# A change to a kernel

A Trainium2 kernel in raw Bass. Each change is traced through the code before it is run; then its result is given, and at the end why.

## The inputs

From the reference program:

~~~python
D_MODEL = 1024
BATCH = 1
SEQ = 512
DEPTH = 1
DEC_BATCH = 1
DEC_SEQ = 1024
PAST_LEN = 128
MIX_DIM = D_MODEL
POOL_WINDOWS = (2, 4, 8, 16)
N_POOL_GROUPS = len(POOL_WINDOWS)
POOL_DIM = MIX_DIM // 2
POOL_GROUP_DIM = POOL_DIM // N_POOL_GROUPS
N_HEADS = 8
QK_NOPE_DIM = 64
QK_ROPE_DIM = 32
V_HEAD_DIM = 64
ATTN_DIM = N_HEADS * V_HEAD_DIM
Q_LORA_RANK = 384
KV_LORA_RANK = 256
ROPE_THETA = 10000.0
Q_BLOCK = 128
IN_PROJ_DIM = POOL_DIM + Q_LORA_RANK + KV_LORA_RANK + QK_ROPE_DIM
N_EXPERTS = 16
CAPACITY_FACTOR = 2
FFN_HIDDEN = 512
LN_EPS = 1e-5
RMS_EPS = 1e-6
DEEPNORM_ALPHA = (2.0 * DEPTH) ** 0.25
DEEPNORM_BETA = (8.0 * DEPTH) ** -0.25
kernel_name = "hybrid_pool_mla_expert_choice_encoder"
_drawn_inputs = setup_inputs
def setup_inputs(seed: int = 0) -> dict:
    key = jax.random.key(seed)
    ks = jax.random.split(key, 24)
    f32 = jnp.float32
    L = DEPTH
    def nrm(k, shape, scale):
        return jax.random.normal(k, shape, f32) * scale
    return {
        "x_prompt": jax.random.normal(ks[0], (BATCH, SEQ, D_MODEL), f32),
        "x_sample": jax.random.normal(ks[1], (DEC_BATCH, DEC_SEQ, D_MODEL), f32),
        "ln_in_g": 1.0 + nrm(ks[2], (D_MODEL,), 0.02),
        "ln_in_b": nrm(ks[3], (D_MODEL,), 0.02),
        "w_in": nrm(ks[4], (L, D_MODEL, IN_PROJ_DIM), D_MODEL ** -0.5),
        "w_pool": nrm(ks[5], (L, N_POOL_GROUPS, POOL_GROUP_DIM, POOL_GROUP_DIM), POOL_GROUP_DIM ** -0.5),
        "pool_scale": 1.0 + nrm(ks[6], (L, POOL_DIM), 0.1),
        "q_norm_g": 1.0 + nrm(ks[7], (L, Q_LORA_RANK), 0.02),
        "w_uq": nrm(ks[8], (L, Q_LORA_RANK, N_HEADS * (QK_NOPE_DIM + QK_ROPE_DIM)), Q_LORA_RANK ** -0.5),
        "kv_norm_g": 1.0 + nrm(ks[9], (L, KV_LORA_RANK), 0.02),
        "w_ukv": nrm(ks[10], (L, KV_LORA_RANK, N_HEADS * (QK_NOPE_DIM + V_HEAD_DIM)), KV_LORA_RANK ** -0.5),
        "w_o": nrm(ks[11], (L, MIX_DIM, D_MODEL), MIX_DIM ** -0.5 * DEEPNORM_BETA),
        "ln1_g": 1.0 + nrm(ks[12], (L, D_MODEL), 0.02),
        "ln1_b": nrm(ks[13], (L, D_MODEL), 0.02),
        "w_router": nrm(ks[14], (L, D_MODEL, N_EXPERTS), D_MODEL ** -0.5),
        "w_gate": nrm(ks[15], (L, N_EXPERTS, D_MODEL, FFN_HIDDEN), D_MODEL ** -0.5),
        "w_up": nrm(ks[16], (L, N_EXPERTS, D_MODEL, FFN_HIDDEN), D_MODEL ** -0.5),
        "w_down": nrm(ks[17], (L, N_EXPERTS, FFN_HIDDEN, D_MODEL), FFN_HIDDEN ** -0.5 * DEEPNORM_BETA),
        "ln2_g": 1.0 + nrm(ks[18], (L, D_MODEL), 0.02),
        "ln2_b": nrm(ks[19], (L, D_MODEL), 0.02),
    }
def setup_inputs(seed=0):
    import zlib
    import numpy as np
    out = dict(_drawn_inputs(seed))
    spreads = {}
    factors = {'ln_in_b': 2.879,
     'q_norm_g': 8.0,
     'kv_norm_g': 8.0,
     'ln2_g': 24.351,
     'ln2_b': 23.88,
     'pool_scale': 4.472,
     'ln1_g': 2.677,
     'ln1_b': 3.73}
    for name, (base, spread) in spreads.items():
        noise = np.random.default_rng([zlib.crc32(name.encode()), seed]).standard_normal(out[name].shape)
        drawn = base * np.exp(spread * noise) if base else spread * noise
        out[name] = __import__('jax').numpy.asarray(drawn.astype(out[name].dtype))
    for name, factor in factors.items():
        out[name] = (out[name] * factor).astype(out[name].dtype)
    return out
~~~

## The kernel

This version passes the check below. Parts that the changes do not touch are left out, as marked.

~~~python
from contextlib import ExitStack
import concourse.bass as bass
from concourse import mybir
import numpy as np
F32, F32R, U32, I32 = mybir.dt.float32, mybir.dt.float32r, mybir.dt.uint32, mybir.dt.int32
ALU, ACT, AX = mybir.AluOpType, mybir.ActivationFunctionType, mybir.AxisListType
P = 128
D = 1024
S_SAMPLE, S_PROMPT = 1024, 512
T = S_SAMPLE + S_PROMPT
N_TILES = T // P
SAMPLE_TILES = S_SAMPLE // P
POOL_WINDOWS = (2, 4, 8, 16)
POOL_DIM, GROUP = 512, 128
N_HEADS, NOPE, ROPE, V_DIM = 8, 64, 32, 64
# ... lines 16 to 18 left out
N_EXPERTS, FFN = 16, 512
CAP_SAMPLE, CAP_PROMPT = 2 * S_SAMPLE // N_EXPERTS, 2 * S_PROMPT // N_EXPERTS
# ... lines 21 to 28 left out
    def sb(self, name, shape, dt=F32):
        return self.ctx.enter_context(self.nc.sbuf_tensor(name, shape, dt))
# ... lines 31 to 53 left out
def phase_project(nc, ident, dram):
    with ExitStack() as ctx:
# ... lines 56 to 84 left out
        ps_u = [m.ps(f"ps_u{b}") for b in range(2)]
# ... lines 86 to 97 left out
        u_done, u_copied, u_stored = m.sem("a_u_done"), m.sem("a_u_copied"), m.sem("a_u_stored")
# ... lines 99 to 139 left out
            def step(i, rows_of_tile, last=False):
                for b in range(2):
                    j = 2 * i + b
                    if not (last and b == 1):
                        for s in range(2):
                            sp.wait_ge(x_centred, 2 * j + s + 1)
                            load_x(rows_of_tile(2 * j + 2 + s), s)
                    for s in range(2):
                        sp.wait_ge(x0_done, 2 * j + s + 1)
                        sp.dma_start(dram["x0"][bass.ds((2 * j + s) * P, P), :], x0[:, s, :]).then_inc(x0_stored[s], 16)
                    cols = bass.ds(j * 2 * P, 2 * P)
                    sp.wait_ge(u_copied, 2 * j + 2)
                    sp.dma_start(dram["uT"].rearrange("(g p) t -> p g t", p=P)[:, :, cols], uT[:, :, :]).then_inc(u_stored, 16)
                    sp.wait_ge(latT_scaled, 4 * j + 4)
                    sp.dma_start(dram["qT"].rearrange("(g p) t -> p g t", p=P)[:, :, cols], qT[:, :, :]).then_inc(q_stored, 16)
                    sp.dma_start(dram["kvT"].rearrange("(g p) t -> p g t", p=P)[:, :, cols], kvT[:, :, :]).then_inc(kv_stored, 16)
                    sp.wait_ge(kr_copied, 2 * j + 2)
                    sp.dma_start(dram["krT"][:, cols], krT[:, :]).then_inc(kr_stored, 16)
                    for s in range(2):
                        sp.wait_ge(v_copied, 2 * j + s + 1)
                        sp.dma_start(dram["v"][bass.ds((2 * j + s) * P, P), :], v_out[:, s, :]).then_inc(v_stored[s], 16)
# ... lines 161 to 194 left out
            def step(i, last=False):
                for b in range(2):
                    j = 2 * i + b
                    more = not (last and b == 1)
                    if more:
                        reciprocal_std(j + 1, 0)
                        reciprocal_std(j + 1, 1)
                    latent_rms(j, 0)
                    if more:
                        add_bias(j + 1, 0)
                        add_bias(j + 1, 1)
                    latent_rms(j, 1)
# ... lines 207 to 210 left out
        def _(act):
            def round_x0T(j, s, slot):
                for h in range(2):
                    act.wait_ge(tr_done, 2 * (2 * j + s) + h + 1)
                    act.activation(x0T_hi[slot][:, 4 * h:4 * h + 4, s * P:(s + 1) * P],
                                   ps_tr[h][:, :].rearrange("p (k t) -> p k t", t=P), ACT.Copy).then_inc(tr_hi_done, 1)
            for c in range(KD + KVT_):
                act.wait_ge(w_loaded[c % RING], 16 * (c // RING + 1))
                if c < KD:
                    act.activation(w_hi[:, c, :], w_raw[:, c % RING, :], ACT.Copy).then_inc(w_hi_done, 1)
                else:
                    act.activation(wv_hi[:, c - KD, :], w_raw[:, c % RING, 0:512], ACT.Copy).then_inc(w_hi_done, 1)
# ... lines 223 to 233 left out
            def copy_u(j, h):
                act.wait_ge(u_done, 2 * j + h + 1)
                act.wait_ge(u_stored, 16 * j)
                act.activation(uT[:, 2 * h:2 * h + 2, :], ps_u[h][:, :].rearrange("p (g t) -> p g t", g=2),
                               ACT.Copy).then_inc(u_copied, 1)
            def copy_latT(j, s):
                act.wait_ge(latT_scaled, 2 * (2 * j + s) + 2)
                act.activation(kvT_hi[:, s, :, :], kvT[:, :, s * P:(s + 1) * P], ACT.Copy).then_inc(kv_hi_done, 1)
                act.wait_ge(kr_stored, 16 * j)
                act.activation(krT[:, s * P:(s + 1) * P], ps_qr[:, Q_RANK:Q_RANK + P], ACT.Copy).then_inc(kr_copied, 1)
            def copy_v(j, s):
                act.wait_ge(v_done, 2 * j + s + 1)
                act.wait_ge(v_stored[s], 16 * j)
                act.activation(v_out[:, s, :], ps_lat[s][:, :], ACT.Copy).then_inc(v_copied, 1)
            def step(i, last=False):
                for b in range(2):
                    j = 2 * i + b
                    for s in range(2):
                        square(j, s)
                        copy_u(j, s)
                        copy_latT(j, s)
                        if not (last and b == 1):
                            round_x0T(j + 1, s, 1 - b)
                    for s in range(2):
                        copy_v(j, s)
# ... lines 259 to 262 left out
        def _(dve):
# ... lines 264 to 282 left out
            def rest_x0T(j, s, slot):
                for h in range(2):
                    dve.wait_ge(tr_hi_done, 2 * (2 * j + s) + h + 1)
                    hi = x0T_hi[slot][:, 4 * h:4 * h + 4, s * P:(s + 1) * P]
# ... lines 287 to 337 left out
            def step(i, positions, last=False):
                for b in range(2):
                    j = 2 * i + b
                    more = not (last and b == 1)
                    if more:
                        statistics(j + 1, 0)
                        statistics(j + 1, 1)
                        normalise(j + 1, 0)
                    scale_latents(j, 0, positions + 2 * b)
                    if more:
                        normalise(j + 1, 1)
                    for s in range(2):
                        if s:
                            scale_latents(j, 1, positions + 2 * b + 1)
                        scale_latT(j, s)
                        if more:
                            rest_x0T(j + 1, s, 1 - b)
# ... lines 355 to 358 left out
        def _(pe):
# ... lines 360 to 384 left out
            def pool_inputs(j, h, slot):
# ... lines 386 to 392 left out
                last.then_inc(u_done, 1)
# ... lines 394 to 417 left out
            def step(i, last=False):
                for b in range(2):
                    j = 2 * i + b
                    more = not (last and b == 1)
                    pe.wait_ge(tr_lo_done, 4 * j + 4)
                    pool_inputs(j, 0, b)
                    transpose_latents(j, 0)
                    if more:
                        transpose_x0(j + 1, 0)
                    latents(j, 1, b)
                    pool_inputs(j, 1, b)
                    transpose_latents(j, 1)
                    if more:
                        transpose_x0(j + 1, 1)
                    for s in range(2):
                        values(j, s)
                    if more:
                        latents(j + 1, 0, 1 - b)
# ... lines 436 to 438 left out
def phase_attention(nc, ident, dram):
    with ExitStack() as ctx:
# ... lines 441 to 512 left out
        def piece_views(n, part):
            _, hi, lo, k, c = pieces[n]
# ... lines 515 to 525 left out
        def _(sp):
# ... lines 527 to 546 left out
            def step(i, last=False):
                if not last:
                    at = [sp.snap((i + 1) * 2 * size) for size in (QK, 1, V_DIM)]
                    sp.wait_ge(v_lo_done, i + 1)
                    sp.wait_ge(w_lo_done, 2 * i + 2)
                    load_weights(*at[0:2])
                    load_v(at[2])
                for b in range(BLOCKS):
                    head, blk = b // 3, b % 3
                    first = POOL_DIM + (2 * i + head) * V_DIM
                    rows = bass.ds(first if last else sp.snap(first), V_DIM)
                    sp.wait_ge(o_scaled, UNITS * i + 2 * b + 2)
                    sp.dma_start(dram["mixT"][rows, blk * BLK:(blk + 1) * BLK], o_out[:, b % 2, :]).then_inc(o_stored[b % 2], 16)
# ... lines 560 to 565 left out
        def _(pool):
# ... lines 567 to 569 left out
            for start, n in ((0, S_SAMPLE), (S_SAMPLE, S_PROMPT)):
# ... lines 571 to 575 left out
                for g, window in enumerate(POOL_WINDOWS):
# ... lines 577 to 583 left out
                    src, dst, other = u_in, sum_a, sum_b
# ... lines 585 to 587 left out
                    while size < window:
                        src, dst, other = dst, other, dst
                        half = size // 2
                        lo, hi = reach + half, width - (reach - 1) - half
                        pool.wait_ge(window_step, steps)
                        pool.tensor_tensor(dst[:, lo:hi], src[:, lo - half:hi - half], src[:, lo + half:hi + half], ALU.add).then_inc(window_step, 1)
# ... lines 594 to 605 left out
        def _(act):
            def round_weights(i):
                act.wait_ge(wk_loaded, 32 * (i + 1))
                act.wait_ge(k_done, 3 * i)
                act.activation(wk_hi[:, :, :], wk_raw[:, :, :, :].rearrange("p t h c -> p t (h c)"), ACT.Copy).then_inc(w_hi_done, 1)
                act.wait_ge(wq_widened, 4 * (i + 1))
                act.wait_ge(q_done, BLOCKS * i)
                act.activation(wq_hi[:, :, :, :], wq_wide[:, :, :, :], ACT.Copy).then_inc(w_hi_done, 1)
            round_weights(0)
            def round_pieces(first, after):
                for n in range(first, after):
                    act.wait_ge(lat_loaded[n % RING], 16 * (n // RING + 1))
                    for out, src, _ in piece_views(n, "hi"):
                        act.activation(out, src, ACT.Copy).then_inc(lat_hi_done, 1)
            def shift_rope(i, b):
                act.wait_ge(q_rotated, BLOCKS * i + b + 1)
                act.wait_ge(q_added, BLOCKS * i + b)
                act.activation(q_moved[:, :], q_work[ROPE:2 * ROPE, :], ACT.Copy).then_inc(q_shifted, 1)
            def round_q(i, b):
# ... lines 625 to 627 left out
                act.activation(q_hi[:, b % 2, :], q_work[:, :], ACT.Copy).then_inc(q_hi_done, 1)
            def round_probsT(i, n):
                unit = unit_of[n]
                for h in range(2):
                    act.wait_ge(o_done, UNITS * i + max(unit - 1, 0))
                    act.wait_ge(t_done, HALVES * i + 2 * n + h + 1)
                    act.activation(pT_hi[unit % 2][half_place(n, h)], ps_t[h][:, :].rearrange("p (k t) -> p k t", t=P),
                                   ACT.Copy).then_inc(t_hi_done, 1)
# ... lines 636 to 644 left out
            def copy_low(i, unit):
                act.wait_ge(o_done, UNITS * i + unit + 1)
                act.wait_ge(o_added, UNITS * i + unit)
                act.activation(o_low[:, :], ps_o[V_DIM:P, 0:2 * P], ACT.Copy).then_inc(o_low_copied, 1)
            def round_keys(i, blocks=range(3)):
                for blk in blocks:
                    act.wait_ge(k_done, 3 * i + blk + 1)
                    for head in range(2):
                        act.activation(k_hi[NOPE:P, head, blk * BLK:(blk + 1) * BLK],
                                       ps_k[blk][head * NOPE:(head + 1) * NOPE, :], ACT.Copy).then_inc(k_hi_done, 1)
            def round_v(i):
                act.wait_ge(v_loaded, 16 * (i + 1))
                act.wait_ge(o_done, UNITS * i)
                act.activation(v_parts[:, :, :, 0, :], v_raw[:, :, :, :], ACT.Copy).then_inc(v_hi_done, 1)
# ... lines 659 to 694 left out
        def _(dve):
            def widen_weights(i):
# ... lines 697 to 699 left out
                for dst, src, size in ((0, NOPE, ROPE), (ROPE, NOPE + half, half), (ROPE + half, NOPE, half), (2 * ROPE, 0, NOPE)):
                    nc.vector.tensor_copy(wq_wide[:, :, :, dst:dst + size], wq_raw[:, :, :, src:src + size]).then_inc(wq_widened, 1)
# ... lines 702 to 710 left out
            def rest_pieces(first, after):
                for n in range(first, after):
                    for x, (out, src, hi) in enumerate(piece_views(n, "lo")):
                        dve.wait_ge(lat_hi_done, splits_before[n] + x + 1)
                        nc.vector.tensor_tensor(out, src, hi, ALU.subtract).then_inc(lat_lo_done, 1)
# ... lines 716 to 802 left out
        def _(pe):
# ... lines 804 to 867 left out
            def step(i, last=False):
                for n in range(STEPS):
                    ahead = next_block(i, n, last)
                    scores(i, n)
                    if n:
                        transpose_probs(i, n - 1)
                    else:
                        pe.wait_ge(lat_lo_done, splits_before[-1])
                    if ahead and n == first_step[steps[n][0]]:
                        query_block(*ahead)
                    for unit, part in output_parts(n):
                        outputs(i, unit, part)
                transpose_probs(i, STEPS - 1)
                if not last:
                    key_block(i + 1, 0)
                    key_block(i + 1, 1)
                outputs(i, UNITS - 2)
                if not last:
                    key_block(i + 1, 2)
                outputs(i, UNITS - 1)
            with pe.Fori(0, PAIRS - 1) as i:
                step(i)
            step(PAIRS - 1, last=True)
class ExpertWeights:
# ... lines 892 to 894 left out
    def __init__(self, m, dram):
        self.dram = dram
        self.raw = m.sb("w_raw", [P, self.N_CHUNKS, self.CHUNK])
        self.hi = [m.sb(f"w_hi{c}", [P, self.CHUNK], F32R) for c in range(self.EARLY)]
# ... lines 899 to 901 left out
    def load(self, sp, e, c):
        if c in self.DOWN:
            rows = slice((c - 4) * 2 * P, (c - 3) * 2 * P)
            src = self.dram["w_down"][bass.ds(e, 1), rows, :].rearrange("e (k p) d -> p (e k) d", p=P)
            dst = self.raw[:, c, :].rearrange("p (k d) -> p k d", d=D)
        else:
            w = self.dram["w_gate" if c in self.GATE else "w_up"]
            cols = slice(c // 2 * self.HALF, (c // 2 + 1) * self.HALF)
            src = w[bass.ds(e, 1), :, cols].rearrange("e (k p) f -> p (e k) f", p=P)
            dst = self.raw[:, c, :].rearrange("p (k f) -> p k f", f=self.HALF)
        sp.dma_start(dst, src).then_inc(self.loaded[c], 16)
def phase_mix(nc, ident, dram, route, experts):
    with ExitStack() as ctx:
        m = Scope(nc, ctx)
        w_raw = experts.raw[:, :, :].rearrange("p c (h d) -> p (c h) d", d=D)
        w_hi = [experts.hi[k // 2][:, k % 2 * D:(k % 2 + 1) * D] for k in range(KD)]
        w_lo = [experts.lo[k // 2][:, k % 2 * D:(k % 2 + 1) * D] for k in range(KD)]
# ... lines 919 to 922 left out
        x0, x1, acc = m.sb("x0_again", [P, 2, D]), m.sb("x1", [P, 2, D]), m.sb("acc_out", [P, 2, D])
        ln_g, ln_b = m.sb("ln1_g_all", [P, D]), m.sb("ln1_b_all", [P, D])
# ... lines 925 to 927 left out
        w_router = m.sb("w_router", [P, KD, N_EXPERTS])
        logitsT, neg_max, e_logits = m.sb("logitsT", [N_EXPERTS, P]), m.sb("router_neg_max", [P, 1]), m.sb("e_logits", [P, N_EXPERTS])
        e_sum, e_inv = m.sb("e_sum", [P, 1]), m.sb("e_inv", [P, 1])
        SAMPLE_ROWS, PROMPT_ROWS, ROWS = slice(0, N_EXPERTS), slice(32, 32 + N_EXPERTS), 32 + N_EXPERTS
        affinity = m.sb("affinity", [P, ROWS])
        affT = m.sb("affT_sample", [N_EXPERTS, S_SAMPLE])
        left = [m.sb(f"topk_left{s}", [ROWS, S_SAMPLE]) for s in range(2)]
        value, index, index_f = m.sb("topk_value", [ROWS, P]), m.sb("topk_index", [ROWS, P], U32), m.sb("topk_index_f", [ROWS, P])
        ps_mix = [m.ps(f"ps_mix{s}", (P, D)) for s in range(2)]
# ... lines 937 to 963 left out
        def steps(eng, step):
            for s in range(2):
                step(s)
            with eng.Fori(1, N_TILES // 2 - 1) as i:
# ... lines 968 to 971 left out
        def has(s, lag):
            return not isinstance(s, int) or lag <= s < N_TILES + lag
        def rows_of(t):
            return PROMPT_ROWS if isinstance(t, int) and t >= SAMPLE_TILES else SAMPLE_ROWS
        @block.sync
        def _(sp):
# ... lines 978 to 997 left out
            def step(s, slot=None):
                slot = s % 2 if slot is None else slot
                if not isinstance(s, int) or s + 2 < N_TILES:
                    sp.wait_ge(mix_lo_done, s + 1)
                    sp.wait_ge(pool_done, s + 1)
                    load_mix(s + 2, slot)
                if not isinstance(s, int) or 0 < s < N_TILES - 1:
                    sp.wait_ge(summed, s)
                    load_x0(s + 1, 1 - slot)
                if isinstance(s, int) and s == N_TILES - 1:
                    sp.wait_ge(w_lo_done, KD)
                    for c in range(experts.N_CHUNKS):
                        experts.load(sp, 0, c)
                if has(s, 1):
                    t = s - 1
                    sp.wait_ge(x1_done, s)
                    sp.dma_start(dram["x1"][bass.ds(t * P, P), :], x1[:, 1 - slot, :]).then_inc(x1_stored[1 - slot], 16)
                    sp.wait_ge(acc_done, s)
                    sp.dma_start(dram["acc"][bass.ds(t * P, P), :], acc[:, 1 - slot, :]).then_inc(acc_stored[1 - slot], 16)
# ... lines 1017 to 1021 left out
        def _(pool):
# ... lines 1023 to 1030 left out
            def step(s, slot=None):
                slot = s % 2 if slot is None else slot
                if not has(s, 0):
                    return
                pool.wait_ge(stats_done, s + 1)
                pool.tensor_tensor(rstd[:, slot:slot + 1], moments[:, slot, 1:2], eps[:, :], ALU.add).then_inc(eps_added, 1)
                pool.wait_ge(eps_added, s + 1)
                pool.tensor_tensor(rstd[:, slot:slot + 1], rstd[:, slot:slot + 1], half_neg[:, :], ALU.pow).then_inc(rstd_done, 1)
                pool.wait_ge(scaled, s + 1)
                pool.tensor_tensor(x1[:, slot, :], x1[:, slot, :], ln_b[:, :], ALU.add).then_inc(x1_done, 1)
            steps(pool, step)
            for c in range(experts.EARLY):
                pool.wait_ge(experts.hi_done, c + 1)
                pool.tensor_tensor(experts.lo[c][:, :], experts.raw[:, c, :], f32(experts.hi[c][:, :]), ALU.subtract).then_inc(experts.lo_done, 1)
        @block.scalar
        def _(act):
            def round_attention(s, slot):
                act.wait_ge(mix_loaded[slot], 16 * ((s - slot) // 2 + 1) if isinstance(s, int) else 8 * (s - slot) + 16)
                if not isinstance(s, int) or s >= 2:
                    act.wait_ge(wo_done, s - 1)
                act.activation(mix_hi[:, slot, 4:8, :], mix_raw[:, slot, :, :], ACT.Copy).then_inc(mix_hi_done, 1)
            def round_pool(s, slot):
                act.wait_ge(pool_done, s + 1)
                act.activation(mix_hi[:, slot, 0:4, :], ps_t[0][:, :].rearrange("p (k t) -> p k t", t=P), ACT.Copy).then_inc(pool_hi_done, 1)
            round_attention(0, 0)
            for n, k in enumerate(K_ORDER):
                act.wait_ge(w_loaded[n], 16)
                act.activation(w_hi[k], w_raw[:, n, :], ACT.Copy).then_inc(w_hi_done, 1)
                if n == 1:
                    round_pool(0, 0)
            def step(s, slot=None):
                slot = s % 2 if slot is None else slot
                if has(s, 2):
                    act.wait_ge(logits_done, s - 1)
                    act.activation(logitsT[:, :], ps_r[0:N_EXPERTS, 0:P], ACT.Copy).then_inc(logits_copied, 1)
                if has(s, -1) and not (isinstance(s, int) and s + 1 >= N_TILES):
                    round_attention(s + 1, 1 - slot)
                    round_pool(s + 1, 1 - slot)
                if has(s, 1):
                    if not isinstance(s, int) or s >= 3:
                        act.wait_ge(acc_stored[1 - slot], 16 * ((s - 1) // 2) if isinstance(s, int) else 8 * (s - 1 - (1 - slot)))
                    act.wait_ge(x1_done, s)
                    act.activation(acc[:, 1 - slot, :], x1[:, 1 - slot, :], ACT.Copy, scale=ALPHA).then_inc(acc_done, 1)
                if has(s, 2):
                    act.wait_ge(r_max_done, s - 1)
                    act.activation(e_logits[:, :], ps_a[:, 0:N_EXPERTS], ACT.Exp, bias=neg_max[:, :],
                                   accum_out=e_sum[:, :]).then_inc(r_exp_done, 1)
                if has(s, 1):
                    for h in range(2):
                        if has(s, 2):
                            act.wait_ge(logits_done, s - 1)
                        act.wait_ge(t_done, 2 * (s - 1) + h + 1)
                        act.activation(x1T[:, 4 * h:4 * h + 4, :], ps_t[h][:, :].rearrange("p (k t) -> p k t", t=P),
                                       ACT.Copy).then_inc(t_copied, 1)
            steps(act, step)
            act.wait_ge(wo_done, N_TILES)
            for c in range(experts.EARLY):
                act.wait_ge(experts.loaded[c], 16)
                act.activation(experts.hi[c][:, :], experts.raw[:, c, :], ACT.Copy).then_inc(experts.hi_done, 1)
        @block.vector
        def _(dve):
# ... lines 1092 to 1110 left out
            def topk_round(r, rows, size, first=False, replace=(None, None)):
                nonlocal now, buffer, n_steps
                if not first:
# ... lines 1114 to 1127 left out
            def early_topk(s, part):
                if isinstance(s, int) and s in EARLY_TOPK:
                    if part == 0 and s == N_TILES - 2:
                        dve.wait_ge(aff_copied, SAMPLE_TILES)
                    for _ in range(EARLY_TOPK[s][part]):
                        r = next(sample_rounds)
                        topk_round(r, SAMPLE_ROWS, S_SAMPLE, first=r == 0, replace=(SAMPLE_ROWS, S_SAMPLE))
            def step(s, slot=None):
                slot = s % 2 if slot is None else slot
                if has(s, -1) and not (isinstance(s, int) and s + 1 >= N_TILES):
# ... lines 1138 to 1140 left out
                if has(s, 2):
                    dve.wait_ge(logits_turned, s - 1)
                    dve.wait_ge(r_exp_done, s - 2)
                    nc.vector.tensor_reduce(neg_max[:, :], ps_a[:, 0:N_EXPERTS], op=ALU.max, axis=AX.X, negate=True).then_inc(r_max_done, 1)
# ... lines 1145 to 1150 left out
                if has(s, 0):
                    if not isinstance(s, int) or s >= 2:
                        dve.wait_ge(t_done, 2 * (s - 1))
                        dve.wait_ge(acc_done, s - 1)
                        dve.wait_ge(x1_stored[slot], 16 * (s // 2) if isinstance(s, int) else 8 * (s - slot))
                    dve.wait_ge(x0_loaded[slot], 16 * (s // 2 + 1) if isinstance(s, int) else 8 * (s - slot) + 16)
# ... lines 1157 to 1162 left out
                    if not isinstance(s, int) or s >= 2:
# ... lines 1164 to 1206 left out
        def _(pe):
            def pool_product(s, slot):
                pe.wait_ge(d_loaded[slot], 16 * ((s - slot) // 2 + 1) if isinstance(s, int) else 8 * (s - slot) + 16)
# ... lines 1210 to 1212 left out
            def output_slices(s, slot, order):
                for n in order:
                    k = K_ORDER[n]
                    if isinstance(s, int) and s == 0:
# ... lines 1217 to 1224 left out
            def step(s, slot=None):
                slot = s % 2 if slot is None else slot
                if has(s, 0):
                    pe.wait_ge(mix_lo_done, s + 1)
                    if not isinstance(s, int) or s >= 2:
# ... lines 1230 to 1233 left out
                if has(s, 2):
                    pe.wait_ge(t_copied, 2 * (s - 1))
                    for k in range(KD):
                        last = nc.tensor.matmul(ps_r[0:N_EXPERTS, 0:P], w_router[:, k, :], x1T[:, k, :], start=k == 0, stop=k == KD - 1)
                    last.then_inc(logits_done, 1)
                if has(s, -1) and not (isinstance(s, int) and s + 1 >= N_TILES):
# ... lines 1240 to 1247 left out
                if has(s, 2):
                    nc.tensor.transpose(ps_a[:, 0:N_EXPERTS], logitsT[:, :], ident[0:N_EXPERTS, 0:N_EXPERTS]).then_inc(logits_turned, 1)
                if has(s, 0):
                    output_slices(s, slot, range(7, KD)).then_inc(wo_done, 1)
                if isinstance(s, int) and s == 1:
                    pe.wait_ge(ln_loaded, 48)
                if has(s, 1):
                    pe.wait_ge(x1_done, s)
                    for h in range(2):
                        if not isinstance(s, int) or s >= 2:
                            pe.wait_ge(t_copied, 2 * (s - 1))
                        if h == 0 and not (isinstance(s, int) and s + 1 >= N_TILES):
                            pe.wait_ge(pool_lo_done, s + 2)
                        for k in range(4):
                            last = nc.tensor.transpose(ps_t[h][:, k * P:(k + 1) * P],
                                                       x1[:, 1 - slot, (4 * h + k) * P:(4 * h + k + 1) * P], ident[:, :])
                        last.then_inc(t_done, 1)
                if has(s, 2):
                    pe.wait_ge(r_aff_done, s - 1)
                    rows = slice(0, rows_of(s - 2).stop)
                    nc.tensor.transpose(ps_a[rows, P:2 * P], affinity[:, rows], ident[:, :]).then_inc(aff_turned, 1)
            steps(pe, step)
            pe.wait_ge(topk_step, TOPK_STEPS)
            for x, source in enumerate((index_f, value)):
                last = nc.tensor.transpose(ps_r[:, x * ROWS:(x + 1) * ROWS], source[:, :], ident[0:ROWS, 0:ROWS])
            last.then_inc(lists_turned, 1)
class OutputNorm:
    SLOTS = 4
    TURNS, SAMPLE_TURNS = N_TILES // SLOTS, SAMPLE_TILES // SLOTS
    def __init__(self, nc, m, dram, experts):
        self.nc, self.dram = nc, dram
        rows = experts.raw[:, :, :].rearrange("p c (h d) -> p (c h) d", d=D)
# ... lines 1280 to 1294 left out
    def load_and_store(self, sp):
        def step(i, dst, first_row, last=False):
            for b in range(self.SLOTS):
                t = self.SLOTS * i + b
                if not last:
                    sp.wait_ge(self.centred, t + 1)
                    self.load(sp, i + 1, b)
                sp.wait_ge(self.y_done, t + 1)
                sp.dma_start(dst[bass.ds(t * P - first_row, P), :], self.y[b]).then_inc(self.stored[b], 16)
        with sp.Fori(0, self.SAMPLE_TURNS) as i:
# ... lines 1305 to 1312 left out
    def deviations_and_sum(self, pool):
# ... lines 1314 to 1318 left out
        def step(i, last=False):
            for b in range(self.SLOTS):
                t = self.SLOTS * i + b
                if not (last and b == self.SLOTS - 1):
                    reciprocal_std(t + 1, (b + 1) % self.SLOTS)
                pool.wait_ge(self.scaled, t + 1)
                pool.tensor_tensor(self.y[b], self.y[b], self.ln_b, ALU.add).then_inc(self.y_done, 1)
# ... lines 1326 to 1328 left out
        with pool.Fori(0, self.TURNS - 1) as i:
            step(i)
        step(self.TURNS - 1, last=True)
    def centre(self, act):
        with act.Fori(0, self.TURNS) as i:
            for b in range(self.SLOTS):
# ... lines 1335 to 1337 left out
                act.activation(self.minus_mean[:, at], self.moments[:, b, 0:1], ACT.Copy, scale=-1.0).then_inc(self.mean_negated, 1)
                act.wait_ge(self.mean_negated, t + 1)
                act.wait_ge(self.rstd_done, t + 1)
                act.activation(self.bias[:, at], self.minus_mean[:, at], ACT.Copy, scale=self.rstd[:, at]).then_inc(self.bias_done, 1)
# ... lines 1342 to 1344 left out
    def statistics_and_product(self, dve):
# ... lines 1346 to 1354 left out
        def step(i, last=False):
            for b in range(self.SLOTS):
                t = self.SLOTS * i + b
                if b < self.SLOTS - 1:
                    statistics(i, b + 1)
                elif not last:
                    statistics(i + 1, 0)
                dve.wait_ge(self.centred, t + 1)
                nc.vector.tensor_tensor(self.y[b], self.y[b], self.ln_g, ALU.mult).then_inc(self.scaled, 1)
        statistics(0, 0)
        dve.wait_ge(self.g_loaded, 16)
        with dve.Fori(0, self.TURNS - 1) as i:
            step(i)
        step(self.TURNS - 1, last=True)
def phase_experts(nc, ident, dram, route, experts):
    with ExitStack() as ctx:
        m = Scope(nc, ctx)
        CS, CP = CAP_SAMPLE, CAP_PROMPT
        N = CS + CP
        FT = FFN // P
        CHUNK, HALF, N_CHUNKS = experts.CHUNK, experts.HALF, experts.N_CHUNKS
        GATE, UP, DOWN = experts.GATE, experts.UP, experts.DOWN
# ... lines 1377 to 1383 stand in the diff
        hT = m.sb("hT_hi_lo", [P, FT, 2 * N], F32R)
        y_s, y_p, y_p_rest = m.sb("y_sample_rows", [CS, D]), m.sb("y_prompt_rows", [CP, D]), m.sb("y_prompt_rest", [CP, D])
        gather_at = [m.sb(f"gather_at{q}", [P, 1], U32) for q in range(2)]
        scatter_at = [m.sb(f"scatter_at{q}", [P, 1], U32) for q in range(2)]
        gate_now = [m.sb(f"gate_now{q}", [P, 1]) for q in range(2)]
        carrier, zero = m.sb("d_wait_carrier", [P, 1]), m.sb("d_zero", [P, 1])
# ... lines 1390 to 1396 stand in the diff
        scattered = [m.sem(f"d_scattered{q}") for q in range(2)]
        index_copied, lists_copied, zeroed, carried = m.sem("d_index_copied"), m.sem("d_lists_copied"), m.sem("d_zeroed"), m.sem("d_carried")
        x_turned, x_hi_done, x_lo_done = m.sem("d_x_turned"), m.sem("d_x_hi_done"), m.sem("d_x_lo_done")
        g_done, u_done, g2_copied, u2_copied, g_added, u_added = (
            m.sem("d_" + x) for x in ("g_done", "u_done", "g2_copied", "u2_copied", "g_added", "u_added"))
        silu_done, h_done, h_hi_done, h_lo_done = (m.sem("d_" + x) for x in ("silu_done", "h_done", "h_hi_done", "h_lo_done"))
        ys_done, yp_done, ys_scaled, yp_rest_scaled, yp_scaled = (
# ... lines 1404 to 1407 left out
        def _(sp):
            for q in range(2):
                sp.wait_ge(gathered[q], 16)
            with sp.Fori(0, N_EXPERTS - 1) as e:
# ... lines 1412 to 1414 left out
            sp.wait_ge(lo_done, N_CHUNKS * N_EXPERTS)
            norm.load_constants(sp)
            sp.wait_ge(scattered[0], 16 * N_EXPERTS)
            for b in range(norm.SLOTS):
                norm.load(sp, 0, b)
            sp.wait_ge(scattered[1], 16 * N_EXPERTS)
            norm.load_and_store(sp)
        @block.gpsimd
        def _(pool):
# ... lines 1424 to 1427 left out
                    pool.tensor_copy(gather_at[q][:, :], route["token"][q][:, bass.ds(e, 1)]).then_inc(index_copied, 1)
            def gather(q, rows):
                n = rows.shape[0]
                pool.indirect_dma_start(rows[:, :], None, dram["x1"],
                                        bass.IndirectOffsetOnAxis(ap=gather_at[q][0:n, 0:1], axis=0)).then_inc(gathered[q], 16)
            def scatter_add(q, rows):
                n = rows.shape[0]
# ... lines 1435 to 1445 stand in the diff
                for q in range(2):
                    pool.wait_ge(gathered[q], 16 * e)
                pool_carrier()
                copy_index(e)
                pool.wait_ge(carried, carriers + 1)
                pool.wait_ge(index_copied, 2 * e + 2)
# ... lines 1452 to 1458 stand in the diff
                pool.wait_ge(yp_scaled, e)
                for q in range(2):
                    pool.wait_ge(scattered[q], 16 * e)
                pool_carrier()
                for q in range(2):
                    pool.tensor_copy(scatter_at[q][:, :], route["token"][q][:, bass.ds(e, 1)]).then_inc(lists_copied, 1)
                    pool.tensor_copy(gate_now[q][:, :], route["gate"][q][:, bass.ds(e, 1)]).then_inc(lists_copied, 1)
# ... lines 1466 to 1476 left out
            def step(e):
                copy_lists(e, 5 * e + 2)
                gather_rows(e + 2, 5 * e + 3)
                scatter_rows(e, 5 * e + 5)
            with pool.Fori(0, N_EXPERTS - 2) as e:
                step(e)
            before = 5 * (N_EXPERTS - 2) + 2
            for e in range(N_EXPERTS - 2, N_EXPERTS):
# ... lines 1485 to 1489 left out
        def _(act):
            def split(e, c, reuse=True):
                act.wait_ge(loaded[c], 16 * e + 16)
                if reuse:
                    if c in GATE:
                        act.wait_ge(g_done, 4 * (e - 1) + c + 2)
                    elif c in UP:
                        act.wait_ge(u_done, 4 * (e - 1) + c + 1)
                    else:
                        act.wait_ge(first_down_used if c == DOWN[0] else yp_done, e)
                act.activation(w_hi[c][:, :], raw[:, c, :], ACT.Copy).then_inc(hi_done, 1)
# ... lines 1501 to 1507 stand in the diff
            for pair in range(4):
                round_x(0, pair)
            def step(e, first=False, last=False):
                for f in range(FT):
                    act.wait_ge(g_done, 4 * e + f + 1)
# ... lines 1513 to 1526 stand in the diff
                    round_x(e + 1, 1)
                    split(e + 1, 2)
                    round_x(e + 1, 2)
                    round_x(e + 1, 3)
                    split(e + 1, 3)
                act.wait_ge(lists_copied, 4 * e + 4)
                act.wait_ge(scattered[0], 16 * e)
                act.wait_ge(ys_done, e + 1)
                act.activation(y_s[:, :], ps_ys[:, :], ACT.Copy, scale=gate_now[0][:, :]).then_inc(ys_scaled, 1)
                act.wait_ge(yp_done, e + 1)
                act.activation(y_p_rest[:, :], ps_yp[CP:2 * CP, :], ACT.Copy, scale=gate_now[1][CP:2 * CP, :]).then_inc(yp_rest_scaled, 1)
            step(0, first=True)
            with act.Fori(1, N_EXPERTS - 1) as e:
                step(e)
            step(N_EXPERTS - 1, last=True)
            norm.centre(act)
        @block.vector
        def _(dve):
            def split(e, c):
                dve.wait_ge(hi_done, N_CHUNKS * e + c + 1)
                nc.vector.tensor_tensor(w_lo[c][:, :], raw[:, c, :], f32(w_hi[c][:, :]), ALU.subtract).then_inc(lo_done, 1)
            def rest_x(e, pair):
# ... lines 1549 to 1555 stand in the diff
                for cols, at in ((slice(0, CS), N + CP), (slice(CS, N), N)):
                    n = cols.stop - cols.start
                    nc.vector.tensor_tensor(hT[:, f, at:at + n], h[:, f % 2, cols], f32(hT[:, f, cols]),
# ... lines 1559 to 1574 stand in the diff
                    dve.wait_ge(u_added, 4 * e + f + 1)
                    nc.vector.tensor_tensor(h[:, f % 2, :], sg[:, f % 2, :], u[:, f % 2, :], ALU.mult).then_inc(h_done, 1)
                rest_h(e, FT - 1)
# ... lines 1578 to 1592 stand in the diff
        @block.tensor
        def _(pe):
            def turn_pair(e, pair):
# ... lines 1596 to 1607 stand in the diff
                    at = slice(k * HALF + f % 2 * P, k * HALF + (f % 2 + 1) * P)
                    if k == KD - 1:
                        nc.tensor.matmul(ps[:, 0:N], w_lo[chunk][:, at], xT[:, k, 0:N], start=False, stop=False)
                        last = nc.tensor.matmul(ps[:, 0:2 * N], w_hi[chunk][:, at], xT[:, k, :], start=False, stop=True)
                    else:
                        nc.tensor.matmul(ps[:, 0:2 * N], w_hi[chunk][:, at], xT[:, k, :], start=k == 0, stop=False)
                        nc.tensor.matmul(ps[:, 0:N], w_lo[chunk][:, at], xT[:, k, 0:N], start=False, stop=False)
                last.then_inc(done, 1)
            def gate_up(e):
                pe.wait_ge(x_lo_done, 4 * e + 4)
                for f in range(FT):
                    pe.wait_ge(lo_done, N_CHUNKS * e + GATE[f // 2] + 1)
                    pe.wait_ge(g_added, 4 * e + f)
# ... lines 1621 to 1623 left out
                    gate_or_up(ps_u, UP[f // 2], f, u_done)
            def down(e, last_expert=False):
                pe.wait_ge(ys_scaled, e)
                hi = slice(0, CS)
                for f in range(FT):
# ... lines 1629 to 1631 left out
                    for half in range(2):
                        cols = slice(half * 512, (half + 1) * 512)
                        wd = slice(f % 2 * D + half * 512, f % 2 * D + (half + 1) * 512)
                        last = three_passes(nc, ps_ys[:, cols], hT[:, f, hi], hT[:, f, N + CP:2 * N], w_hi[c][:, wd], w_lo[c][:, wd],
# ... lines 1636 to 1641 left out
                for f in range(FT):
                    for half in range(2):
                        cols = slice(half * 512, (half + 1) * 512)
                        wd = slice(f % 2 * D + half * 512, f % 2 * D + (half + 1) * 512)
                        c = DOWN[f // 2]
                        nc.tensor.matmul(ps_yp[:, cols], hT[:, f, CS:CS + 2 * CP], w_hi[c][:, wd], start=f == 0, stop=False)
                        last = nc.tensor.matmul(ps_yp[:, cols], hT[:, f, CS:CS + 2 * CP], w_lo[c][:, wd], start=False, stop=f == FT - 1)
# ... lines 1649 to 1651 left out
            for pair in range(4):
                turn_pair(0, pair)
            with pe.Fori(0, N_EXPERTS - 1) as e:
                gate_up(e)
                down(e)
            gate_up(N_EXPERTS - 1)
            down(N_EXPERTS - 1, last_expert=True)
# ... lines 1659 to 1676 left out
INPUTS = {
    "x_sample": (S_SAMPLE, D), "x_prompt": (S_PROMPT, D), "ln_in_g": (D,), "ln_in_b": (D,),
    "w_in": (D, IN_DIM), "w_pool": (4, GROUP, GROUP), "pool_scale": (POOL_DIM,), "q_norm_g": (Q_RANK,),
    "w_uq": (Q_RANK, N_HEADS * QK), "kv_norm_g": (KV_RANK,), "w_ukv": (KV_RANK, N_HEADS * (NOPE + V_DIM)),
    "w_o": (D, D), "ln1_g": (D,), "ln1_b": (D,), "w_router": (D, N_EXPERTS),
    "w_gate": (N_EXPERTS, D, FFN), "w_up": (N_EXPERTS, D, FFN), "w_down": (N_EXPERTS, FFN, D),
    "ln2_g": (D,), "ln2_b": (D,),
}
SCRATCH = {
    "x0": (T, D), "uT": (POOL_DIM, T), "qT": (Q_RANK, T), "kvT": (KV_RANK, T), "krT": (P, T), "v": (T, 512), "dT": (POOL_DIM, T),
    "mixT": (D, T), "x1": (T, D), "acc": (T, D),
}
def build(nc, phases="ABCD"):
# ... lines 1690 to 1696 left out
    dram["y_prompt"] = nc.dram_tensor("y_prompt", (S_PROMPT, D), F32, kind="ExternalOutput").ap()
    dram["y_sample"] = nc.dram_tensor("y_sample", (S_SAMPLE, D), F32, kind="ExternalOutput").ap()
    with ExitStack() as ctx:
        m = Scope(nc, ctx)
        ident = m.sb("ident", [P, P])
        ident_zero = m.sem("ident_zero")
        with nc.Block() as block:
            @block.gpsimd
            def _(pool):
                pool.memset(ident[:, :], 0.0).then_inc(ident_zero, 1)
                pool.wait_ge(ident_zero, 1)
                pool.affine_select(out=ident[:, :], in_=ident[:, :], compare_op=ALU.not_equal, fill=1.0, base=0,
                                   pattern=[[-1, P]], channel_multiplier=1).then_inc(ident_zero, 1)
        if "A" in phases:
            phase_project(nc, ident, dram)
        if "B" in phases:
            phase_attention(nc, ident, dram)
        route = {"token": [m.sb(f"route_token{q}", [P, N_EXPERTS], U32) for q in range(2)],
                 "gate": [m.sb(f"route_gate{q}", [P, N_EXPERTS]) for q in range(2)]}
        experts = ExpertWeights(m, dram)
        if "C" in phases:
            phase_mix(nc, ident, dram, route, experts)
        if "D" in phases:
            phase_experts(nc, ident, dram, route, experts)
def kernel(**inputs):
# ... lines 1722 to 1729 left out
    return out["y_prompt"].reshape(1, S_PROMPT, D), out["y_sample"].reshape(1, S_SAMPLE, D)
~~~

## The check

Each version is built for the chip and then run in the instruction-level simulator with its race detector on. The run must end, and the outputs must be finite and agree with the reference within bounds. A version can fail by a data race, a semaphore race, a deadlock, NaN or inf, wrong values, a read of memory that it has not written, or a refusal by the build. The simulator fills memory that was never written with NaN and refuses most reads of bytes that still belong to an earlier tile.

## Change 1, to the kernel above

~~~diff
--- before.py
+++ after.py
@@ -1377,7 +1377,7 @@
         raw, loaded = experts.raw, experts.loaded
         w_hi = experts.hi + [m.sb(f"w_hi{c}", [P, CHUNK], F32R) for c in range(experts.EARLY, N_CHUNKS)]
         w_lo = experts.lo + [m.sb(f"w_lo{c}", [P, CHUNK], F32R) for c in range(experts.EARLY, N_CHUNKS)]
-        x_rows, x_rows_p = m.sb("x_rows_sample", [CS, D]), m.sb("x_rows_prompt", [CP, D])
+        x_rows, x_rows_p = m.sb("x_rows_sample", [CS, D]), m.sb("x_rows_prompt", [P, D])
         xT = m.sb("xT_hi_lo", [P, KD, 2 * N], F32R)
         g2, u2, g, u = (m.sb(x, [P, 2, N]) for x in ("gate_rest", "up_rest", "gate", "up"))
         sg, h = m.sb("silu_gate", [P, 2, N]), m.sb("h", [P, 2, N])
@@ -1390,7 +1390,7 @@
         ps_g, ps_u = m.ps("ps_gate"), m.ps("ps_up")
         ps_x = [m.ps(f"ps_xT{b}") for b in range(2)]
         ps_ys, ps_yp = m.ps("ps_y_sample", (P, D)), m.ps("ps_y_prompt", (P, D))
-        ps_turn = [ps_x[pair % 2][:, :] for pair in range(4)]
+        ps_turn = [ps_x[pair % 2][:, :].rearrange("p (k t) -> p k t", t=2 * P) for pair in range(4)]
         hi_done, lo_done = experts.hi_done, experts.lo_done
         first_down_used = m.sem("d_first_down_used")
         gathered = [m.sem(f"d_gathered{q}") for q in range(2)]
@@ -1435,11 +1435,12 @@
                 pool.indirect_dma_start(dram["acc"], bass.IndirectOffsetOnAxis(ap=scatter_at[q][0:n, 0:1], axis=0),
                                         rows[:, :], None, compute_op=ALU.add).then_inc(scattered[q], 16)
             pool.memset(zero[:, :], 0.0).then_inc(zeroed, 1)
+            pool.memset(x_rows_p[:, :], 0.0).then_inc(zeroed, 1)
             copy_index(0)
-            pool.wait_ge(zeroed, 1)
+            pool.wait_ge(zeroed, 2)
             pool.wait_ge(index_copied, 2)
             gather(0, x_rows)
-            gather(1, x_rows_p)
+            gather(1, x_rows_p[0:CP, :])
             norm.fill(pool)
             def gather_rows(e, carriers):
                 pool.wait_ge(carried, carriers)
@@ -1452,7 +1453,7 @@
                 pool.wait_ge(x_turned, 4 * e)
                 pool_carrier()
                 gather(0, x_rows)
-                gather(1, x_rows_p)
+                gather(1, x_rows_p[0:CP, :])
             def copy_lists(e, carriers):
                 pool.wait_ge(carried, carriers)
                 pool.wait_ge(ys_scaled, e)
@@ -1501,7 +1502,7 @@
             def round_x(e, pair):
                 act.wait_ge(x_turned, 4 * e + pair + 1)
                 act.activation(xT[:, 2 * pair:2 * pair + 2, 0:N],
-                               ps_turn[pair][:, 0:2 * N].rearrange("p (k t) -> p k t", t=N), ACT.Copy).then_inc(x_hi_done, 1)
+                               ps_turn[pair][:, :, 0:N], ACT.Copy).then_inc(x_hi_done, 1)
             def round_h(e, f):
                 act.wait_ge(h_done, 4 * e + f + 1)
                 act.activation(hT[:, f, 0:N], h[:, f % 2, :], ACT.Copy).then_inc(h_hi_done, 1)
@@ -1513,14 +1514,14 @@
                     act.activation(g2[:, f % 2, :], ps_g[:, N:2 * N], ACT.Copy).then_inc(g2_copied, 1)
                     if f:
                         round_h(e, f - 1)
+                    act.wait_ge(g_added, 4 * e + f + 1)
+                    act.activation(sg[:, f % 2, :], g[:, f % 2, :], ACT.Silu).then_inc(silu_done, 1)
+                    act.wait_ge(u_done, 4 * e + f + 1)
+                    act.activation(u2[:, f % 2, :], ps_u[:, N:2 * N], ACT.Copy).then_inc(u2_copied, 1)
                     if f < 2:
                         split(e, 4 + f, reuse=not first)
                     elif not last:
                         split(e + 1, f - 2)
-                    act.wait_ge(g_added, 4 * e + f + 1)
-                    act.activation(sg[:, f % 2, :], g[:, f % 2, :], ACT.Silu).then_inc(silu_done, 1)
-                    act.wait_ge(u_done, 4 * e + f + 1)
-                    act.activation(u2[:, f % 2, :], ps_u[:, N:2 * N], ACT.Copy).then_inc(u2_copied, 1)
                 round_h(e, FT - 1)
                 if not last:
                     round_x(e + 1, 0)
@@ -1549,7 +1550,7 @@
                 dve.wait_ge(x_hi_done, 4 * e + pair + 1)
                 hi = f32(xT[:, 2 * pair:2 * pair + 2, 0:N])
                 nc.vector.tensor_tensor(xT[:, 2 * pair:2 * pair + 2, N:2 * N],
-                                        ps_turn[pair][:, 0:2 * N].rearrange("p (k t) -> p k t", t=N), hi,
+                                        ps_turn[pair][:, :, 0:N], hi,
                                         ALU.subtract).then_inc(x_lo_done, 1)
             def rest_h(e, f):
                 dve.wait_ge(h_hi_done, 4 * e + f + 1)
@@ -1559,16 +1560,18 @@
                                             ALU.subtract).then_inc(h_lo_done, 1)
             for pair in range(4):
                 rest_x(0, pair)
-            def step(e, last=False):
+            def step(e, first=False, last=False):
                 for f in range(FT):
                     dve.wait_ge(g2_copied, 4 * e + f + 1)
                     nc.vector.tensor_tensor(g[:, f % 2, :], ps_g[:, 0:N], g2[:, f % 2, :], ALU.add).then_inc(g_added, 1)
                     if f:
                         rest_h(e, f - 1)
-                    if f < 2:
-                        split(e, 4 + f)
-                    elif not last:
-                        split(e + 1, f - 2)
+                    if f == 0 and not first:
+                        split(e, 3)
+                    elif f in (1, 2):
+                        split(e, 3 + f)
+                    elif f == 3 and not last:
+                        split(e + 1, 0)
                     dve.wait_ge(u2_copied, 4 * e + f + 1)
                     nc.vector.tensor_tensor(u[:, f % 2, :], ps_u[:, 0:N], u2[:, f % 2, :], ALU.add).then_inc(u_added, 1)
                     dve.wait_ge(silu_done, 4 * e + f + 1)
@@ -1578,15 +1581,16 @@
                 if not last:
                     rest_x(e + 1, 0)
                     rest_x(e + 1, 1)
-                    split(e + 1, 2)
+                    split(e + 1, 1)
                     rest_x(e + 1, 2)
                     rest_x(e + 1, 3)
-                    split(e + 1, 3)
+                    split(e + 1, 2)
                 dve.wait_ge(scattered[1], 16 * e)
                 dve.wait_ge(yp_rest_scaled, e + 1)
                 nc.vector.scalar_tensor_tensor(out=y_p[:, :], in0=ps_yp[0:CP, :], scalar=gate_now[1][0:CP, :], in1=y_p_rest[:, :],
                                                op0=ALU.mult, op1=ALU.add).then_inc(yp_scaled, 1)
-            with dve.Fori(0, N_EXPERTS - 1) as e:
+            step(0, first=True)
+            with dve.Fori(1, N_EXPERTS - 1) as e:
                 step(e)
             step(N_EXPERTS - 1, last=True)
             norm.statistics_and_product(dve)
@@ -1596,12 +1600,14 @@
                 if pair == 0:
                     for q in range(2):
                         pe.wait_ge(gathered[q], 16 * e + 16)
+                    if isinstance(e, int) and e == 0:
+                        pe.wait_ge(zeroed, 2)
                 elif pair > 1:
                     pe.wait_ge(x_lo_done, 4 * e + pair - 1)
                 for k in range(2):
                     src = slice((2 * pair + k) * P, (2 * pair + k + 1) * P)
-                    nc.tensor.transpose(ps_turn[pair][:, k * N:k * N + CS], x_rows[:, src], ident[:, :])
-                    last = nc.tensor.transpose(ps_turn[pair][:, k * N + CS:(k + 1) * N], x_rows_p[:, src], ident[0:CP, 0:CP])
+                    nc.tensor.transpose(ps_turn[pair][:, k, 0:P], x_rows[:, src], ident[:, :])
+                    last = nc.tensor.transpose(ps_turn[pair][:, k, P:2 * P], x_rows_p[:, src], ident[:, :])
                 last.then_inc(x_turned, 1)
             def gate_or_up(ps, chunk, f, done):
                 for k in range(KD):
~~~

### Trace

1. The diff by hunk.
 - `x_rows_p` grows from [64, 1024] to [128, 1024].
 - `ps_turn` becomes a [P, k, 256] view of each `ps_x` bank.
 - Pool adds a memset of `x_rows_p`, `zeroed` reaches 2, and the gathers take `x_rows_p[0:CP, :]`.
 - `round_x` and `rest_x` read `[:, :, 0:N]`.
 - ACT moves `split` behind the Silu and the `u2` copy.
 - DVE shifts its splits one place later, with `step(0, first=True)` peeled.
 - PE adds `wait_ge(zeroed, 2)` and transposes all 128 rows of `x_rows_p`.

2. Sizes. CS = 2·1024/16 = 128, CP = 64, N = 192. An SBUF tensor with fewer partitions reserves its bytes on all of them, so `x_rows_p` still takes 4096 bytes per partition. Space does not grow.

3. PSUM view. The hardware bank holds 512 fp32. With `t=2 * P` = 256, k is 2. For k=0 the transposes write columns 0:128 and 128:256; for k=1, 256:384 and 384:512. All four fit one 2 KiB bank if `ps_x` has the default of one bank; the default's line is left out, but `ps_g[:, 0:2 * N]` (384 columns) under the same default and the explicit `(P, D)` for larger ones agree with 512. Readers take 0:192 and 256:448: 128 sample tokens and 64 prompt tokens. The source and `xT[:, 2*pair:2*pair+2, 0:N]` are both [128, 2, 192]. The layout yields the same values as before.

4. Do the new transposes read unwritten bytes? `x_rows_p[:, src]` covers rows 0 to 127. Rows 0:64 come from the gather, rows 64:128 from `pool.memset(x_rows_p[:, :], 0.0)`. Pool issues the memset before the gathers; PE at e=0, pair 0 waits for both `gathered` and `zeroed` at 2. The full memset makes rows 64:128 finite, and no printed later write touches them. The zero columns land in 192:256 and 448:512, which nobody reads. The operand is [128,128] with a [128,128] identity, legal for TensorE.

5. Does the memset race with the first gather, both writing rows 0:64? Pool waits `zeroed >= 2` before `gather(0, ...)`. The two increments are the only printed ones, so a count of 2 requires both memsets. The Trainium skill's GPSIMD page warns that successive Pool instructions do not synchronise the cores; this wait supplies the missing order. Later gathers wait `x_turned` at 4e, where all transposes of the preceding expert have finished with `x_rows_p`.

6. Calls from the loop pass a symbolic expert to `turn_pair`, so `isinstance(e, int) and e == 0` is false. The wait was made by PE in the prologue, earlier in its own stream, so it covers them. `gather` uses `rows.shape[0]` = 64 and `rows[:, :]`, both valid on a slice.

7. Chunk numbers from the waits in ACT `split`: c=0 needs g_done +2, c=2 needs +4, c=1 needs u_done +2, c=3 needs +4. So GATE is (0, 2), UP (1, 3), DOWN (4, 5), N_CHUNKS 6. Chunks 0 to 3 of expert 0 were supplied by phase C, since the old loop only split 4 and 5 there.

8. DVE's new order. Step 0: none at f=0, (0,4) at f=1, (0,5) at f=2, (1,0) at f=3, then (1,1), (1,2). Step 1: (1,3) at f=0, (1,4), (1,5), (2,0), (2,1), (2,2). Step 7 runs (7,3), (7,4), (7,5), (8,0), (8,1), (8,2). Step 15: (15,3), (15,4), (15,5). Each chunk occurs once in ascending order, so `lo_done` = 6e+c+1 still names chunk c, ending at 96, which is what SP waits for.

9. ACT's order: (e,4) at f=0, (e,5) at f=1, (e+1,0) at f=2, (e+1,1) at f=3, tail (e+1,2), (e+1,3). Also ascending, so `hi_done` names the right chunk.

10. Can ACT and DVE block each other? ACT at f waits `g_added` 4e+f+1. DVE reaches that add after finishing f-1, whose split needs ACT's split from f-2 or earlier: DVE f=1 needs (e,4) from ACT f=0; f=2 needs (e,5) from ACT f=1; f=3 needs (e+1,0) from ACT f=2. DVE f=0 needs (e,3), made in ACT's preceding tail. `rest_h(e, f-1)` needs `round_h(e, f-1)`, which ACT issues before the `g_added` wait. DVE then waits `u2_copied` and `silu_done` for f, both before ACT's split at f. No cycle.

11. Tail: DVE `rest_x` 0 and 1 need ACT `round_x` 0 and 1; DVE (e+1,1) needs ACT f=3. ACT (e+1,2) waits `g_done` 4e+4, already reached by gate_up(e). DVE `rest_x` 2 follows ACT's `round_x` 2. PE pair 2 waits `x_lo_done` 4(e+1)+1, from `rest_x` pair 0, issued before any split. ACT (e+1,3) needs its load; SP's wait lines (1412 to 1414) are left out. The load must follow DVE's (e,3), now done at step e, f=0, long before this tail, and the SP order by ascending `lo_done` would not stall.

12. Does PE starve? gate_up(e) at f=2 needs `lo_done` 6e+4. From expert 1 on DVE supplies it at f=0 after the first gate add, dependent on PE's gate at f=0 and on ACT's preceding tail; for expert 0 phase C supplied it. down(e) needs chunks 4 and 5, supplied at f=1 and f=2. PE at f=2 and f=3 does not need chunk 0 of e+1. No cycle; expert 15 f=3 has no split on either side.

13. Later splits and reuse of `w_lo`: each DVE split waits the matching `hi_done`, behind an ACT split that waited for PE's last use: `w_lo[3]` for e=1 follows u_done 4. ACT's down splits wait `first_down_used` or `yp_done` at e. Later reads of `raw` remain guarded by `lo_done` at SP's final wait.

14. ACT buffers after the move: Silu writes `sg[f%2]`, last read by DVE's multiply at f-2. ACT has waited `h_done` 4e+f in `round_h(e, f-1)`, or `round_h(e-1, 3)` for f=0, covering that read and the `u2` read as well. At f=3, `sg[1]` is free after `h_done` 4e+3.

15. Peeled DVE step 0 uses integer waits, including `scattered[1]` at 0; ACT's own step 0 waits likewise on `scattered[0]` at 0. The loop covers 1 to 14 and the last step 15: 16 in total.

16. Forecast: no fault follows from the printed lines. The riskiest new access is PE's read of rows 64:128 of `x_rows_p`, closed by the full memset and `pe.wait_ge(zeroed, 2)`. The shifted splits keep both counting orders and stay acyclic. The unseen SP wait lines leave a small doubt.

Verdict before the run: it passes the check (chance of passing: 91 in 100).

### Result

The version passed the check. It also gave the right result on a Trainium2 chip.

## Why change 1 passed

A near version failed with a data race:

~~~text
RaceCondition: Serialization hazard (Pool instruction with Q7 core 4 writing SBUF partitions 64-79 then Pool instruction with Q7 core 0 writing SBUF partitions 64-79): the earlier instruction is Pool instruction #181 and engine Pool is only synchronized with Pool instructions through #180 when the current instruction issues; two Q7 cores both reading, or both writing, the same 16 SBUF partitions at the same time can corrupt data and hang the Pool engine (seen on trn2 hardware). Make the Pool engine wait for the earlier instruction's completion before it issues the current one.
Earlier instruction:
[cut]
~~~

From that version to this one:

~~~diff
--- before.py
+++ after.py
@@ -1436,5 +1436,5 @@
                                         rows[:, :], None, compute_op=ALU.add).then_inc(scattered[q], 16)
             pool.memset(zero[:, :], 0.0).then_inc(zeroed, 1)
-            pool.memset(x_rows_p[CP:P, :], 0.0).then_inc(zeroed, 1)
+            pool.memset(x_rows_p[:, :], 0.0).then_inc(zeroed, 1)
             copy_index(0)
             pool.wait_ge(zeroed, 2)
~~~

The riskiest place is the pair of adjacent Pool memsets. `pool.memset(zero[:, :], 0.0)` covers 128 partitions from start 0, and no wait stands before the next memset. Because `pool.memset(x_rows_p[:, :], 0.0)` also starts at 0, core k serves the same 16 partitions in both, and core 4 has 64-79 each time.

The near version wrote `x_rows_p[CP:P, :]`, which starts at 64. Pool cores count from the operand's start partition, so core 0 then served 64-79 while core 4 could still be writing them for the earlier memset. The message reports "Q7 core 4 writing SBUF partitions 64-79 then Pool instruction with Q7 core 0"; the part of it printed here names no tensors, so the `zero` memset followed by the partial one is the likely pair. The two tensors are different: the shared partitions are the hazard, not shared bytes.

The deciding rule comes from the message. The skill's GPSIMD page supplies the related fact that consecutive Pool instructions are no barrier between cores.

The full memset also writes rows 0:64, which the first gather overwrites. `pool.wait_ge(zeroed, 2)` puts both memsets before it. On PE, the wait on `zeroed` and the `gathered` waits cover the first read of all 128 rows.

The trace in hindsight. The forecast was right. Steps 4 and 5 close the unwritten rows and the order of memset against gather. Neither tests the two memsets against each other: step 5 cites the warning about Pool cores but applies it only to the gather, and the start partition that keeps the pair safe is never named. Step 3 rests on the left-out default of `ps`, step 7 on the left-out value of `EARLY`, step 11 on SP's left-out waits, and step 12 on the left-out wait for the UP chunk. The pass settles those doubts for this version in the simulator, and the chip's result was right too.

To carry over. When a Pool memset or copy is added beside another Pool compute instruction with no wait between them, compare the operands' start partitions even if the tensors differ. A changed start can give the same 16 partitions to two cores.
